# Input projection: every weight pair computed with plain block products in place of the seven-product scheme

A Trainium2 kernel in Tile, reviewed for correctness before it was run.

## The reference

~~~python
import jax, jax.numpy as jnp
from jax import lax
import numpy as np
D_MODEL = 2048
BATCH = 1
SEQ = 512
DEPTH = 1
DEC_BATCH = 8
DEC_SEQ = 4
PAST_LEN = 4096
PAGE_SIZE = 128
D_MIX = D_MODEL
W_A = D_MIX // 2
W_B = D_MIX - W_A
HGRN_EXPAND = 128
H_A = W_A // HGRN_EXPAND
DK = HGRN_EXPAND
DV = W_A // H_A
CONV_W = 3
N_META = 16
CHUNK = 64
EPS = 1e-6
F_FLOOR = 1e-30
SPLITS = (W_A, W_A, W_A, W_A, W_B, W_B, W_B, W_B)
D_IN = sum(SPLITS)
kernel_name = "hymba_hgrn2_shortconv_decode_step"
def rmsnorm(x, w):
    xf = x.astype(jnp.float32)
    y = xf * lax.rsqrt(jnp.mean(xf * xf, axis=-1, keepdims=True) + EPS)
    return (y * w.astype(jnp.float32)).astype(x.dtype)
def hgrn_chunk(S, inp):
    q, k, g, v = inp
    L = q.shape[1]
    G = jnp.cumsum(g, axis=1)
    causal = jnp.tril(jnp.ones((L, L), dtype=bool))[None, :, :, None, None]
    diff = G[:, :, None] - G[:, None, :]
    decay = jnp.where(causal, jnp.exp(jnp.minimum(diff, 0.0)), 0.0)
    A = jnp.sum(q[:, :, None] * k[:, None] * decay, axis=-1)
    o = (jnp.einsum('btsh,bshv->bthv', A, v)
         + jnp.einsum('bthk,bhkv->bthv', q * jnp.exp(G), S))
    G_last = G[:, -1]
    S_new = (jnp.exp(G_last)[..., None] * S
             + jnp.einsum('bshk,bshv->bhkv', k * jnp.exp(G_last[:, None] - G), v))
    return S_new, o
def hgrn_prompt(q, k, g, v):
    Bn = q.shape[0]
    S0 = jnp.zeros((Bn, H_A, DK, DV), jnp.float32)
    S, o_meta = hgrn_chunk(S0, (q[:, :N_META], k[:, :N_META], g[:, :N_META], v[:, :N_META]))
    def to_chunks(a):
        r = a[:, N_META:]
        n = r.shape[1] // CHUNK
        return r.reshape(Bn, n, CHUNK, *r.shape[2:]).swapaxes(0, 1)
    S, o_rest = lax.scan(hgrn_chunk, S, (to_chunks(q), to_chunks(k), to_chunks(g), to_chunks(v)))
    o_rest = o_rest.swapaxes(0, 1).reshape(Bn, -1, H_A, DV)
    return jnp.concatenate([o_meta, o_rest], axis=1), S
def short_conv(u, buf, w):
    T = u.shape[1]
    pad = jnp.concatenate([buf.astype(u.dtype), u], axis=1)
    y = sum(w[j] * pad[:, j:j + T] for j in range(CONV_W))
    return y, pad[:, -(CONV_W - 1):]
def mixer_layer(h, l, S0, buf, prompt, w_in, conv_w, lb_param, hgrn_norm_w, w_out,
                pre_norm_w, post_norm_w):
    Bn, T, _ = h.shape
    hn = rmsnorm(h, pre_norm_w[l])
    proj = jnp.einsum('btd,de->bte', hn, w_in[l]).astype(jnp.float32)
    q, fz, i, za, bg, cg, xt, zb = jnp.split(proj, list(np.cumsum(SPLITS)[:-1]), axis=-1)
    lb_w = jax.nn.softmax(lb_param.astype(jnp.float32), axis=0)
    lb_all = jnp.cumsum(lb_w, axis=0) - lb_w[0]
    lb = lb_all[l].reshape(H_A, DK)
    fz = fz.reshape(Bn, T, H_A, DK)
    f = lb + (1.0 - lb) * jax.nn.sigmoid(fz)
    log_f = jnp.log(jnp.maximum(f, F_FLOOR))
    k = (1.0 - lb) * jax.nn.sigmoid(-fz)
    q = q.reshape(Bn, T, H_A, DK)
    v = i.reshape(Bn, T, H_A, DV)
    if prompt:
        o, S = hgrn_prompt(q, k, log_f, v)
    else:
        S, o = hgrn_chunk(S0.astype(jnp.float32), (q, k, log_f, v))
    o = rmsnorm(o, hgrn_norm_w[l]).reshape(Bn, T, W_A) * jax.nn.silu(za)
    if prompt:
        buf = jnp.zeros((Bn, CONV_W - 1, W_B), jnp.float32)
    c, new_buf = short_conv(cg * xt, buf, conv_w[l].astype(jnp.float32))
    yb = bg * c * jax.nn.silu(zb)
    mix = jnp.einsum('bte,ed->btd', jnp.concatenate([o, yb], axis=-1).astype(h.dtype), w_out[l])
    h = h + rmsnorm(mix, post_norm_w[l])
    return h, S, new_buf
def setup_inputs(seed: int = 0) -> dict:
    key = jax.random.key(seed)
    ks = jax.random.split(key, 12)
    f32 = jnp.float32
    return {
        "x_prompt": jax.random.normal(ks[0], (BATCH, SEQ, D_MODEL), f32),
        "x_sample": jax.random.normal(ks[1], (DEC_BATCH, DEC_SEQ, D_MODEL), f32),
        "state_hgrn": 0.5 * jax.random.normal(ks[2], (DEPTH, DEC_BATCH, H_A, DK, DV), f32),
        "state_conv": jax.random.normal(ks[3], (DEPTH, DEC_BATCH, CONV_W - 1, W_B), f32),
        "meta_tokens": jax.random.normal(ks[4], (N_META, D_MODEL), f32),
        "w_in": jax.random.normal(ks[5], (DEPTH, D_MODEL, D_IN), f32) * D_MODEL ** -0.5,
        "conv_w": jax.random.normal(ks[6], (DEPTH, CONV_W, W_B), f32) * CONV_W ** -0.5,
        "lb_param": 0.5 * jax.random.normal(ks[7], (DEPTH, H_A * DK), f32),
        "hgrn_norm_w": 1.0 + 0.02 * jax.random.normal(ks[8], (DEPTH, DV), f32),
        "w_out": jax.random.normal(ks[9], (DEPTH, D_MIX, D_MODEL), f32) * D_MIX ** -0.5,
        "pre_norm_w": 1.0 + 0.02 * jax.random.normal(ks[10], (DEPTH, D_MODEL), f32),
        "post_norm_w": 1.0 + 0.02 * jax.random.normal(ks[11], (DEPTH, D_MODEL), f32),
    }
def reference(x_prompt, x_sample, state_hgrn, state_conv, meta_tokens, w_in, conv_w, lb_param,
              hgrn_norm_w, w_out, pre_norm_w, post_norm_w):
    Bp = x_prompt.shape[0]
    meta = jnp.broadcast_to(meta_tokens[None].astype(x_prompt.dtype), (Bp, N_META, D_MODEL))
    hp = jnp.concatenate([meta, x_prompt], axis=1)
    hs = x_sample
    Sp_list, bp_list, Ss_list, bs_list = [], [], [], []
    for l in range(DEPTH):
        hp, Sp, bp = mixer_layer(hp, l, None, None, True, w_in, conv_w, lb_param, hgrn_norm_w,
                                 w_out, pre_norm_w, post_norm_w)
        hs, Ss, bs = mixer_layer(hs, l, state_hgrn[l], state_conv[l], False, w_in, conv_w,
                                 lb_param, hgrn_norm_w, w_out, pre_norm_w, post_norm_w)
        Sp_list.append(Sp.astype(x_prompt.dtype))
        bp_list.append(bp.astype(x_prompt.dtype))
        Ss_list.append(Ss.astype(state_hgrn.dtype))
        bs_list.append(bs.astype(state_conv.dtype))
    y_prompt = hp[:, N_META:]
    y_sample = hs
    new_hgrn_prompt = jnp.stack(Sp_list)
    new_conv_prompt = jnp.stack(bp_list)
    new_hgrn_sample = jnp.stack(Ss_list)
    new_conv_sample = jnp.stack(bs_list)
    return (y_prompt, y_sample, new_hgrn_prompt, new_conv_prompt, new_hgrn_sample, new_conv_sample)
_drawn_inputs = setup_inputs
def setup_inputs(seed=0):
    import zlib
    import numpy as np
    out = dict(_drawn_inputs(seed))
    spreads = {}
    factors = {}
    for name, (base, spread) in spreads.items():
        noise = np.random.default_rng([zlib.crc32(name.encode()), seed]).standard_normal(out[name].shape)
        drawn = base * np.exp(spread * noise) if base else spread * noise
        out[name] = __import__('jax').numpy.asarray(drawn.astype(out[name].dtype))
    for name, factor in factors.items():
        out[name] = (out[name] * factor).astype(out[name].dtype)
    return out
~~~

## The kernel before

This version passed the check below.

Parts that the change does not touch are left out, as marked.

~~~python
from contextlib import ExitStack
import concourse.bass as bass
import concourse.tile as tile
from concourse import mybir
from concourse.masks import make_identity
from concourse._compat import with_exitstack
F32 = mybir.dt.float32
F32R = mybir.dt.float32r
F16 = mybir.dt.float16
BF16 = mybir.dt.bfloat16
I32 = mybir.dt.int32
U8 = mybir.dt.uint8
AF = mybir.ActivationFunctionType
ALU = mybir.AluOpType
AX = mybir.AxisListType
PSUM = bass.MemoryType.PSUM
P = 128
D = 2048
KT = D // P
SEQ = 512
NM = 16
NB = 8
TS = 4
NS = NB * TS
H = 8
LS = NM
L0 = NM + NS
TOK = NM + NS + SEQ
NOUT = NS + SEQ
W = SEQ // 2
MS = SEQ
EPS = 1e-6
FLOOR = 1e-30
KC = 8
TH = TOK // 2
LEVELS = (1, 2, 4, 8, 16, 32, 64)
KI = (0, 2, 1, 3)
QI = (2, 0, 3, 1)
EARLY = 7
PAIRS = ((1, 2, 0), (0, 3, 8), (5, 6, 6), (4, 7, 8))
PLAIN = 2
MAGIC = float(0x5F3759DF + (14 << 23))
EXP = 0x7F800000
class _InOrder:
    def __init__(self, tc, eng):
        self.tc, self.eng = tc, eng
    def __getattr__(self, name):
        op = getattr(self.eng, name)
        return lambda *a, **k: self.tc.keep_in_program_order(op(*a, **k))
@with_exitstack
def hymba_kernel(
# ... lines 52 to 56 left out
):
    nc = tc.nc
    V, A, G, T = (_InOrder(tc, e) for e in (nc.vector, nc.scalar, nc.gpsimd, nc.tensor))
    const = ctx.enter_context(tc.tile_pool(name="const", bufs=1))
    wpool = ctx.enter_context(tc.tile_pool(name="wpool", bufs=1))
    mixp = ctx.enter_context(tc.tile_pool(name="mixp", bufs=1))
    ps_mm = ctx.enter_context(tc.tile_pool(name="ps_mm", bufs=3, space=PSUM))
    mid = ExitStack()
    ps_lv = mid.enter_context(tc.tile_pool(name="ps_lv", bufs=2, space=PSUM))
    ps_o = mid.enter_context(tc.tile_pool(name="ps_o", bufs=1, space=PSUM))
    ps_tr = mid.enter_context(tc.tile_pool(name="ps_tr", bufs=2, space=PSUM))
    xin = ExitStack()
    xpool = xin.enter_context(tc.tile_pool(name="xpool", bufs=1, side="right"))
    XN = ("b11", "b21", "b22", "t1", "t2", "t3", "t4")
    xo = {n: xpool.tile([P, 2, KC, TH], F16, name=f"x_{n}") for n in XN}
    big = mixp.tile([P, KT * TOK], F32, name="big")
    bf = big.rearrange("p (h k t) -> p h k t", h=2, k=KT)
    flat = big[:, 0:KT * NOUT]
    mixf = flat.rearrange("p (e t) -> p e t", e=KT)
    att = ExitStack()
    awide = att.enter_context(tc.tile_pool(name="awide", bufs=1))
    b12 = [awide.tile([P, KC, TH], F16, name=f"b12_{i}", tag=t) for i, t in enumerate(("s0", "vbd"))]
    def xop(n):
        if n == "b12":
            return b12
        return [xo[n][:, i] for i in range(2)]
    pre = ExitStack()
    xr = pre.enter_context(tc.tile_pool(name="xr", bufs=1))
    xs = xr.tile([56, D], F32, name="xs")
    xp = [xr.tile([P, D], F32, name=f"xp{i}") for i in range(4)]
    ident = const.tile([P, P], F32, name="ident")
    make_identity(nc, ident)
    epst = const.tile([P, 1], F32, name="epst")
    V.memset(epst, EPS)
    mask = const.tile([P, 8, W], U8, name="mask")
    bm = const.tile([3 * NS, NB], F32, name="bm")
    cst = const.tile([P, 8, 18], F32, name="cst")
    lbp = xr.tile([8, P], F32, name="lbp")
    wpr = xr.tile([16, P], F32, name="wpr")
    rest = const.tile([32, P], F32, name="rest")
# ... lines 97 to 100 left out
    NP = len(units) // 2
    raws = {}
    ws = {}
    sws = {}
    wts = {}
    def wide(t):
        return t.rearrange("p (k two) e -> p k (two e)", two=2)
    def load_w(p, key):
        i, j = int(key[0]) - 1, int(key[1]) - 1
        raw = wpool.tile([P, KC, P], F32, name=f"raw{key}_{p}", tag="raw", bufs=6)
        c0 = units[2 * p + i]
        src = w2d[j * KC * P:(j + 1) * KC * P, c0:c0 + P]
        nc.sync.dma_start(raw, src.rearrange("(k p) e -> p k e", p=P))
        raws[p, key] = raw
    def load_pair(p):
        if p < NP:
            for key in ("11", "21", "22", "12"):
                load_w(p, key)
        elif p < NP + 4:
            load_to(2 * (p - NP) + 2)
    nld = npr = 0
    def load_to(n):
        nonlocal nld
        while nld < min(n, KT):
            for kc in range(KT // KC):
                raw = wpool.tile([P, KC, P], F32, name=f"rawo_{nld}_{kc}", tag="raw", bufs=6)
                dp, c = divmod(nld * 2 + kc, 4)
                src = w_out[0][c * SEQ:(c + 1) * SEQ, dp * W:(dp + 1) * W]
                nc.sync.dma_start(wide(raw), src.rearrange("(k p) e -> p k e", p=P))
                raws.setdefault(nld, []).append(raw)
            nld += 1
    def prep_to(n):
        nonlocal npr
        load_to(n)
        while npr < min(n, KT):
            for kc in range(KT // KC):
                raw = raws[npr][kc]
                wh = wpool.tile([P, KC, P], F32R, name=f"wh_{npr}_{kc}", tag="w", bufs=8)
                wl = wpool.tile([P, KC, P], F32R, name=f"wl_{npr}_{kc}", tag="w", bufs=8)
                A.copy(wh, raw)
                V.tensor_tensor(wl, raw, wh.bitcast(F32), op=ALU.subtract)
                wts.setdefault(npr, []).append((wh, wl))
            raws.pop(npr)
            npr += 1
    xsm = x_sample.rearrange("b t d -> (b t) d").rearrange("(g h r) d -> h g r d", h=2, r=8)
# ... lines 146 to 162 left out
    par = const.tile([P, P], F32, name="par")
# ... lines 164 to 170 left out
    warm = ps_mm.tile([P, SEQ], F32, name="warm", tag="mm")
    def keep_busy(n):
        for _ in range(n):
            T.matmul(warm[:, 0:P], ident, ident, start=True, stop=True)
    keep_busy(8)
    pt = ps_o.tile([P, SEQ], F32, name="pt_pre", tag="o")
    def cw(j, c):
        return par[:, 64 + j * 8 + c:64 + j * 8 + c + 1]
    ssp = const.tile([P, 5, 2], F32, name="ssp")
    rst = const.tile([P, 3, 5], F32, name="rst")
    onesb = const.tile([P, P], BF16, name="onesb")
    ones = xr.tile([P, P], F32, name="ones")
    ones_r = const.tile([P, P], F32R, name="ones_r")
    V.memset(ones, 1.0)
    V.tensor_copy(ones_r, ones)
    V.tensor_copy(onesb, ones)
    V.memset(ssp, 1.0)
    junk = [wpool.tile([P, KC * P], BF16, name=f"junk{i}", tag="junk", bufs=1) for i in range(1)][0]
    junk2 = xo["t4"].rearrange("p h k t -> p (h k t)")[:, 0:KC * P].bitcast(BF16)
    def power(dst, src, magic):
        V.tensor_scalar(dst.bitcast(I32), src.bitcast(I32), 1, None, op0=ALU.logical_shift_right)
        V.tensor_scalar(dst.bitcast(I32), dst.bitcast(I32), -1.0, magic, op0=ALU.mult, op1=ALU.add)
        V.tensor_scalar(dst.bitcast(I32), dst.bitcast(I32), EXP, None, op0=ALU.bitwise_and)
    def scale_of_tokens():
        t = par[:, 116:117]
        T.transpose(pt[:, 0:16], wpr, ident[0:16, 0:16])
        V.tensor_copy(wpre, pt[:, 0:16])
        V.tensor_reduce(t, wpre, axis=AX.X, op=ALU.max, apply_absolute_value=True)
        V.tensor_tensor(t, t, t, op=ALU.mult)
        T.transpose(pt[0:1, 128:256], t, ident)
        m = par[0:1, 117:118]
        V.tensor_reduce(m, pt[0:1, 128:256], axis=AX.X, op=ALU.max)
        T.matmul(pt[:, 256:257], ones[0:1, :], m, start=True, stop=True)
        power(sxk[:, 0:1], pt[:, 256:257], float(0x5F3759DF + (8 << 23)))
        V.tensor_scalar(wsc, wpre, sxk[:, 0:1], None, op0=ALU.mult)
        V.tensor_scalar(sxk[:, 1:2], sxk[:, 0:1].bitcast(I32), -1.0, float(381 << 23), op0=ALU.mult, op1=ALU.add)
    def squares(p, keys):
        t = sws.setdefault(p, wpool.tile([P, 8], F32, name=f"sq_{p}", tag="sq", bufs=4))
        for key in keys:
            c = ("11", "12", "21", "22").index(key)
            A.activation(junk, raws[p, key].rearrange("p k e -> p (k e)"), AF.Square, accum_out=t[:, c:c + 1])
    def scale_of_weights(p, cols=(0, 4), tag="tr"):
        t = sws[p]
        sb = wpool.tile([P, 1], BF16, name=f"sb_{p}_{cols[0]}", tag="sb", bufs=3)
        sc = wpool.tile([P, 3], F32, name=f"sc_{p}_{cols[0]}", tag="sc", bufs=4)
# ... lines 216 to 218 left out
        ps = pool.tile([P, SEQ], F32, name=f"pss_{p}_{cols[0]}", tag=tag)
        T.matmul(ps[:, 0:1], onesb, sb, start=True, stop=True)
        power(sc[:, 0:1], ps[:, 0:1], MAGIC)
        V.tensor_scalar(sc[:, 1:2].bitcast(I32), sc[:, 0:1].bitcast(I32), -1.0, sxk[:, 1:2], op0=ALU.mult, op1=ALU.add)
        G.tensor_scalar(sc[:, 2:3], sc[:, 1:2], -1.0, None, op0=ALU.mult)
        return sc
    scs = {}
    def split_w(p, key, raw):
        w = wpool.tile([P, 2, KC, P], F16, name=f"w{key}_{p}", tag="w", bufs=8)
        s = scs[p][int(key[0] == "2")][:, 0:1]
        A.activation(w[:, 0], raw, AF.Copy, scale=s)
        V.scalar_tensor_tensor(w[:, 1].rearrange("p k e -> p (k e)"), raw.rearrange("p k e -> p (k e)"), s,
                               w[:, 0].rearrange("p k e -> p (k e)"), op0=ALU.mult, op1=ALU.subtract)
        ws[p, key] = w
    def sum_w(p, key, a, b, into=None):
        t = into if into is not None else wpool.tile([P, KC, P], F32, name=f"{key}_{p}", tag="ssum", bufs=2)
        G.tensor_tensor(t, a, b, op=ALU.add)
        raws[p, key] = t
    def prep_steps(p):
        r = lambda key: raws[p, key]
        if p < PLAIN:
            yield lambda: squares(p, ("11", "21"))
            yield lambda: squares(p, ("22", "12"))
            yield lambda: scs.__setitem__(p, [scale_of_weights(p)] * 2)
            for key in ("11", "21", "22", "12"):
                yield lambda key=key: split_w(p, key, r(key))
            return
        def s0():
            squares(p, ("11", "21", "22", "12"))
            sum_w(p, "s1", r("21"), r("22"))
        def s1():
            scs[p] = [scale_of_weights(p)] * 2
            sum_w(p, "s2", r("s1"), r("11"))
            split_w(p, "11", r("11"))
        def s2():
            split_w(p, "s1", r("s1"))
            sum_w(p, "s3", r("21"), r("11"), into=r("21"))
        def s3():
            split_w(p, "s2", r("s2"))
            sum_w(p, "s4", r("s2"), r("12"))
        def s4():
            split_w(p, "12", r("12"))
        def s5():
            split_w(p, "s3", r("s3"))
        def s6():
            split_w(p, "s4", r("s4"))
            split_w(p, "22", r("22"))
        yield from (s0, s1, s2, s3, s4, s5, s6)
    side = {"gen": None, "every": 0, "n": 0}
    def start(gen, every):
        side.update(gen=gen, every=every, n=0)
    def finish_side():
        while side["gen"] is not None:
            if next(side["gen"], 0) == 0:
                side["gen"] = None
    def tick():
        side["n"] += 1
        if side["gen"] is not None and side["n"] % side["every"] == 0:
            if next(side["gen"], 0) == 0:
                side["gen"] = None
    def mmk(o, w, x, k, off, first, last, onto=False):
        xh, xl = (t[:, k, off:TH] for t in x)
        T.matmul(o, w[:, 0, k, :], xh, start=first, stop=False, skip_group_check=onto)
        T.matmul(o, w[:, 0, k, :], xl, start=False, stop=False, skip_group_check=onto)
        T.matmul(o, w[:, 1, k, :], xh, start=False, stop=last, skip_group_check=onto)
    def mmtile(name, off):
        return ps_mm.tile([P, SEQ], F32, name=name, tag="mm")[:, 0:TH - off]
    def product(o, p, key, xn, off, first, last):
        w, x = ws[p, key], xop(xn)
        for k in range(KC):
            mmk(o, w, x, k, off, first and k == 0, last and k == KC - 1, p >= PLAIN and not first)
            tick()
    def put(p, i, dst, o, add=None):
        c = scs[p][i]
        if add is None:
            A.activation(dst, o, AF.Copy, scale=c[:, 1:2])
        elif i == 0:
            V.scalar_tensor_tensor(dst, o, c[:, 1:2], add, op0=ALU.mult, op1=ALU.add)
        else:
            V.scalar_tensor_tensor(dst, o, c[:, 2:3], add, op0=ALU.mult, op1=ALU.subtract)
    def pair(p, off, sink, extra=()):
        n = TH - off
        load_pair(p + 2)
        nxt = list(prep_steps(p + 1)) if p + 1 < NP else [lambda: None] * 5 + [lambda: prep_to(1), lambda: prep_to(2)]
        step, extra = iter(nxt), iter(extra)
        if p < PLAIN:
            for hf in range(2):
                xa, xb = (("b11", "b21"), ("b12", "b22"))[hf]
                for i, a in enumerate(("1", "2")):
                    o = mmtile(f"mm{p}_{hf}_{i}", off)
                    for key, xn, st, en in ((a + "1", xa, True, False), (a + "2", xb, False, True)):
                        next(step, lambda: None)()
                        next(extra, lambda: None)()
                        product(o, p, key, xn, off, st, en)
                    sink(i, hf, o, None)
            for key in ("11", "12", "21", "22"):
                ws.pop((p, key))
            return
        aa = mmtile(f"ma{p}", off)
        cc = mmtile(f"mc{p}", off)
        bb = mmtile(f"mb{p}", off)
        s1, s2, s15 = (ev.tile([P, TH], F32, name=f"{t}_{p}", tag=t)[:, 0:n] for t in ("e1", "e2", "e15"))
        plan = (
            ("11", "b11", aa, True, True, lambda: put(p, 0, s1, aa)),
            ("s1", "t1", cc, True, True, lambda: put(p, 0, s15, cc, s1)),
            ("s2", "t2", bb, True, True, lambda: put(p, 0, s2, bb, s1)),
            ("12", "b21", aa, False, True, lambda: sink(0, 0, aa, None)),
            ("s3", "t3", bb, False, True, lambda: sink(1, 1, bb, s15)),
            ("s4", "b22", cc, False, True, lambda: sink(0, 1, cc, s2)),
            ("22", "t4", bb, False, True, lambda: sink(1, 0, bb, s1)),
        )
        for key, xn, o, st, en, then in plan:
            next(step)()
            product(o, p, key, xn, off, st, en)
            then()
            ws.pop((p, key))
    def norm_x(x, n, i):
        s0, z, r = rst[:n, 0, i:i + 1], rst[:n, 1, i:i + 1], rst[:n, 2, i:i + 1]
        A.activation(junk[:n], x[:, 0:D // 2], AF.Square, accum_out=ssp[:n, i, 0:1])
        V.scalar_tensor_tensor(junk2[:n], x[:, D // 2:D], 1.0, x[:, D // 2:D], op0=ALU.mult,
                               op1=ALU.mult, accum_out=ssp[:n, i, 1:2])
        V.tensor_tensor(s0, ssp[:n, i, 0:1], ssp[:n, i, 1:2], op=ALU.add)
        A.activation(r, s0, AF.Sqrt, bias=epst[0:n], scale=1.0 / D)
        V.tensor_scalar(z, s0, -0.5 / D, -0.5 * EPS, op0=ALU.mult, op1=ALU.add)
        V.reciprocal(r, r)
        V.scalar_tensor_tensor(z, r, z, r, op0=ALU.mult, op1=ALU.mult)
        V.scalar_tensor_tensor(r, z, 1.5, r, op0=ALU.add, op1=ALU.mult)
        for c in range(2):
            c = slice(c * D // 2, (c + 1) * D // 2)
            V.tensor_scalar(x[:, c], x[:, c], r, None, op0=ALU.mult)
    def turn_x(hf, k):
        pool, tag = ((ps_tr, "tr"), (ps_lv, "lv"))[k % 2]
        ps = pool.tile([P, SEQ], F32, name=f"xt{hf}_{k}", tag=tag)[:, 0:TH]
        ks = slice(k * P, (k + 1) * P)
        a = 32 * hf
        T.transpose(ps[:, 0:24], xs[a:a + 24, ks], ident[a:a + 24, a:a + 24])
        for b in range(2):
            T.transpose(ps[:, 24 + b * P:24 + (b + 1) * P], xp[2 * hf + b][:, ks], ident)
        A.activation(bf[:, hf, k, :], ps, AF.Copy, scale=wsc[:, k:k + 1])
        if k % 2:
            n = f"b{1 + k // KC}{1 + hf}"
            kk = slice((k - 1) % KC, (k - 1) % KC + 2)
            h, l = xop(n)
            G.tensor_copy(h[:, kk], bf[:, hf, k - 1:k + 1])
            V.tensor_tensor(l[:, kk], bf[:, hf, k - 1:k + 1], h[:, kk], op=ALU.subtract)
    def t_steps():
        b11, b21, b12_, b22 = (bf[:, hf, KC * j:KC * j + KC] for hf in range(2) for j in range(2))
        def do(n, dst, a, b, op, eng, sign, c):
            c = slice(4 * c, 4 * c + 4)
            d = dst[:, c].rearrange("p k t -> p (k t)")
            h, l = (t[:, c].rearrange("p k t -> p (k t)") for t in xop(n))
            eng.tensor_tensor(d, a[:, c].rearrange("p k t -> p (k t)"), b[:, c].rearrange("p k t -> p (k t)"), op=op)
            A.activation(h, d, AF.Copy, scale=sign)
            V.scalar_tensor_tensor(l, d, sign, h, op0=ALU.mult, op1=ALU.subtract)
        for args in (("t1", b11, b11, b12_, ALU.subtract, G, 1.0), ("t3", b12_, b22, b12_, ALU.subtract, G, 1.0),
                     ("t2", b22, b22, b11, ALU.add, V, -1.0), ("t4", b21, b22, b21, ALU.subtract, V, 1.0)):
            for c in range(2):
                yield lambda args=args, c=c: do(*args, c)
    scale_of_tokens()
    norm_x(xs, 56, 0)
    norm_x(xp[0], P, 1)
    squares(0, ("11",))
    keep_busy(8)
    norm_x(xp[1], P, 2)
    squares(0, ("12",))
    sc0 = scale_of_weights(0, (0, 2))
    scs[0] = [sc0, None]
    split_w(0, "11", raws[0, "11"])
    load_pair(1)
    f0 = [mmtile(f"mm0_{j}", 0) for j in range(3)]
    def plain(o, a, hf, k):
        xn = f"b{1 + k // KC}{1 + hf}"
        mmk(o, ws[0, f"{a}{1 + k // KC}"], xop(xn), k % KC, 0, k == 0, k == KT - 1)
    LAG = 4
    for k in range(KT + LAG):
        if k < KT:
            turn_x(0, k)
        if k == 3:
            split_w(0, "12", raws[0, "12"])
        if k == 6:
            norm_x(xp[2], P, 3)
        if k >= LAG:
            plain(f0[0], "1", 0, k - LAG)
    squares(0, ("21", "22"))
    scs[0][1] = scale_of_weights(0, (2, 4))
    split_w(0, "21", raws[0, "21"])
    norm_x(xp[3], P, 4)
    split_w(0, "22", raws[0, "22"])
    for k in range(KT):
        plain(f0[1], "2", 0, k)
        if k >= 4:
            turn_x(1, k - 4)
        if k == 2:
            lt = ps_o.tile([P, SEQ], F32, name="pt_lb", tag="o")
            T.transpose(lt[:, 32:40], lbp, ident[0:8, 0:8])
            V.tensor_copy(lb, lt[:, 32:40])
    maskf = wpool.tile([P, 8, P], F32, name="maskf", tag="raw", bufs=6)
    scr = wpool.tile([NB * 2, 1024], F32, name="scr", tag="raw", bufs=6)
# ... lines 417 to 420 left out
    for k in range(KT):
        if k < 4:
            turn_x(1, 12 + k)
        if k in (4, 8, 12):
            next(steps1)()
        plain(f0[2], "1", 1, k)
    V, A, G, T = nc.vector, nc.scalar, nc.gpsimd, nc.tensor
    lbm = const.tile([P, 8], F32, name="lbm")
    lbe = const.tile([P, 8], F32, name="lbe")
    V.tensor_tensor(lbm, lb, lb, op=ALU.max)
    V.tensor_tensor(lbm, lb, lbm, op=ALU.subtract)
    A.activation(lbe, lbm, AF.Sigmoid)
    A.activation(lbm, lbm, AF.Sigmoid, scale=-1.0)
    V.reciprocal(lbm, lbm)
    V.tensor_tensor(lbe, lbe, lbm, op=ALU.mult)
    V.reciprocal(lbm, lbe)
    V.tensor_tensor(lbe, lbe, lbm, op=ALU.mult)
    V.tensor_tensor(lb, lbe, lbe, op=ALU.subtract)
    V.tensor_scalar(oml, lb, -1.0, 1.0, op0=ALU.mult, op1=ALU.add)
    V.tensor_copy(mask[:, :, 0:P], maskf)
    V.tensor_copy(mask[:, :, P:W], maskf)
    cbuf = const.tile([P, 8, 16], F32, name="cbuf")
    pt = ps_o.tile([P, SEQ], F32, name="pt_rest", tag="o")
# ... lines 444 to 449 left out
    ev = xin.enter_context(tc.tile_pool(name="ev", bufs=1, side="right"))
    work = att.enter_context(tc.tile_pool(name="work", bufs=1))
    a_t = work.tile([P, 2 * W + P], F32, name="a_t")
    as_t = work.tile([NS, NS], F32, name="as_t")
    q_m = work.tile([P, 320], F32R, name="q_m")
    fold = work.tile([2 * NS, NS], F32, name="fold")
    half = work.tile([2 * NS, 2], F32, name="half")
    ssq = work.tile([P, 5], F32, name="ssq")
    for t in (a_t, as_t):
        G.memset(t, 0.0)
    A.activation(q_m, ident[:, 0:1].to_broadcast([P, 320]), AF.Copy, scale=0.0)
    V.tensor_tensor(fold, ident[0:2 * NS, 0:NS], ident[0:2 * NS, NS:2 * NS], op=ALU.add)
    V.tensor_reduce(half, bm[0:2 * NS].rearrange("p (b two) -> p two b", two=2),
                    axis=mybir.AxisListType.X, op=ALU.add)
    G.memset(ssq, 1.0)
    def tl(name, n, bufs=1, p=P, dt=F32, pool=None):
        return (pool or work).tile([p, n], dt, name=name, tag=name, bufs=bufs)
    def pairs(t, m):
        return (t[:, 0:2 * (m + W)].rearrange("p (two s) -> p two s", two=2)[:, :, 0:W]
                .rearrange("p two (n q) -> p n two q", q=2 * m)[:, :, :, 0:m])
    def halves(t, m):
        return t.rearrange("p (n two m) -> p n two m", two=2, m=m)
    def spread(t, n, m):
        return t.rearrange("p two (n o) -> p n two o", o=1).to_broadcast([P, n, 2, m])
    def sequence(t, hf, off, ms, q_order=False):
        e, od = (W, 0) if q_order else (0, W)
        n = 3 if off == 0 else 2
        m = t[:, ms:ms + 16 * n].rearrange("p (g h r) -> p g h r", h=2, r=8)[:, :, hf, :]
        r = t[:, od + P * hf:od + P * hf + P]
        yield m, slice(0, 8 * n), 8
        yield t[:, e + P * hf:e + P * hf + P], slice(8 * n, 8 * n + P), None
        yield r[:, ::-1], slice(8 * n + P, 8 * n + 2 * P), None
    def put_sequence(p, i, t, hf, off, ms, o, add, q_order=False):
        for d, c, r in sequence(t, hf, off, ms, q_order):
            def cut(s):
                s = s[:, c]
                return s.rearrange("p (g r) -> p g r", r=r) if r else s
            put(p, i, d, cut(o), cut(add) if add is not None else None)
    def two(t):
        return t.rearrange("p (h t) -> p h t", h=2)
    def head(h, p0, first=None):
        f = tl("f", 640)
        vt = tl("vt", 624)
        def fi(i, hf, o, add):
            put_sequence(p0, i, (f, vt)[i], hf, 0, MS, o, add)
        if first:
            fi(0, 0, first[0], None)
            fi(1, 0, first[1], None)
            o = mmtile("mm0_3", 0)
            for k in range(KT):
                if k % 4 == 0:
                    next(steps1)()
                plain(o, "2", 1, k)
                if k == 2:
                    fi(0, 1, first[2], None)
            for key in ("11", "12", "21", "22"):
                ws.pop((0, key))
            fi(1, 1, o, None)
        else:
            pair(p0, 0, fi)
        A.copy(
            vt[:, MS + L0:624].rearrange("p (r t) -> p r t", r=2),
# ... lines 512 to 515 left out
        def qz(i, hf, o, add):
            nonlocal q
            if i == 0:
                if q is None:
                    finish_side()
                    q = tl("q", 640)
                put_sequence(p0 + 1, i, q, hf, 8, MS, o, add, True)
            else:
                put(p0 + 1, i, two(g)[:, hf], o, add)
                zs = ev.tile([P, TH - 8], F32, name="zs", tag="xt")
                A.activation(zs, two(g)[:, hf], AF.Sigmoid)
                V.tensor_tensor(two(g)[:, hf], two(g)[:, hf], zs, op=ALU.mult)
        pair(p0 + 1, 8, qz, t_steps() if first else ())
        kb = tl("kb", 640)
        fu, ku = f[:, 0:MS + L0], kb[:, 0:MS + L0]
        A.activation(ku, fu, AF.Sigmoid, scale=-1.0)
        A.activation(fu, fu, AF.Sigmoid)
        V.tensor_scalar(fu, fu, oml[:, h:h + 1], lb[:, h:h + 1], op0=ALU.mult, op1=ALU.add)
        V.tensor_scalar(fu, fu, FLOOR, None, op0=ALU.max)
        V.tensor_scalar(ku, ku, oml[:, h:h + 1], None, op0=ALU.mult)
        start(attend(h, f, kb, q, vt, g), 6 if h == H - 1 else 10)
    def attend(h, f, kb, q, vt, g):
        s0 = awide.tile([P, NB, P], F32, name="s0", tag="s0")
        nc.gpsimd.dma_start(s0, state_hgrn[0, :, h].rearrange("b k v -> k b v"))
        vps = ps_tr.tile([P, SEQ], F32, name="vps", tag="tr")
        for j in range(4):
            T.transpose(vps[:, j * P:(j + 1) * P], vt[:, j * P:(j + 1) * P], ident)
        v = tl("v", SEQ)
        A.copy(v, vps)
        yield
        vps2 = ps_tr.tile([P, SEQ], F32, name="vps2", tag="tr")
        T.transpose(vps2[0:NM, 0:P], vt[:, MS:MS + NM], ident)
# ... lines 548 to 554 left out
        V.tensor_tensor(vh[NS:2 * NS], vps2[NS:2 * NS, P:2 * P], vh[NS:2 * NS].bitcast(F32),
                        op=ALU.subtract)
        def sums(a, b, n, shaped, tag):
            pd = work.tile([P, n], F32, name="pd", tag=tag, bufs=2 if tag == "kc" else 1)
            hl = awide.tile([P, NB * P], F32R, name="vbd", tag="vbd")
            hi, lo = hl[:, 0:n], hl[:, n:2 * n]
            V.tensor_tensor(shaped(pd), a, b, op=ALU.mult)
            A.copy(hi, pd)
            V.tensor_tensor(lo, pd, hi.bitcast(F32), op=ALU.subtract)
            yield
            ps = ps_lv.tile([P, SEQ], F32, name="lv0", tag="lv")
            T.matmul(ps[:, 0:n], ones_r, hi, start=True, stop=False)
            T.matmul(ps[:, 0:n], ones_r, lo, start=False, stop=True)
            return ps
        def level_s(li, m):
            pss = ps_tr.tile([P, SEQ], F32, name="lvs", tag="tr")[0:NS, 0:NS]
            T.matmul(pss, kb[:, MS + NM:MS + L0], q[:, MS:MS + NS], start=True, stop=True)
            mk = mask[0:NS, li, 0:NS]
            if m:
                V.copy_predicated(halves(as_t, m)[:, :, 1, :], halves(mk, m)[:, :, 1, :],
                                  halves(pss, m)[:, :, 1, :])
            else:
                V.copy_predicated(as_t, mk, pss)
        def swap(t):
            return t[:, 0:SEQ].rearrange("p (h c) -> p h c", h=2)
        ps = yield from sums(swap(kb)[:, ::-1, :], swap(q), SEQ, swap, "kt")
        V.copy_predicated(
            a_t[:, 0:SEQ].rearrange("p (r c) -> p r c", c=P),
# ... lines 583 to 594 left out
        def split_states(r):
            hl = awide.tile([P, NB * P], F32R, name="vbd", tag="vbd")
            src = s0[:, 4 * r:4 * r + 4, :].rearrange("p b v -> p (b v)")
            A.copy(hl[:, 0:SEQ], src)
            G.tensor_tensor(hl[:, SEQ:2 * SEQ], src, hl[:, 0:SEQ].bitcast(F32), op=ALU.subtract)
            s0r.append(hl)
        def old_states(r):
            hl = s0r[r]
            ps = ps_tr.tile([P, SEQ], F32, name="pss", tag="tr")
            for i in range(2):
                c = (2 * r + i) * 2 * NS
                hi, lo = (hl[:, a + i * W:a + (i + 1) * W] for a in (0, SEQ))
                if i:
                    T.matmul(ps[0:NS, 0:W], q_m[:, c:c + NS], lo, start=False, stop=False)
                T.matmul(ps[0:2 * NS, 0:W], q_m[:, c:c + 2 * NS], hi, start=(i == 0), stop=(i == 1))
                if i == 0:
                    T.matmul(ps[0:NS, 0:W], q_m[:, c:c + NS], lo, start=False, stop=False)
            for i in range(2):
                o = ps[0:2 * NS, i * P:(i + 1) * P]
                if r == 0 and i == 0:
                    V.tensor_scalar(sel, o, half[:, 0:1], None, op0=ALU.mult)
                else:
                    V.scalar_tensor_tensor(sel, o, half[:, i:i + 1], sel, op0=ALU.mult, op1=ALU.add)
        p4 = None
        pm = f
        for li, m in enumerate(LEVELS):
            n = W // (2 * m)
            if m == 1:
                ps = yield from sums(pairs(kb, 1)[:, :, ::-1, :], pairs(q, 1), W, lambda t: halves(t, 1), "kc")
            else:
                kc = tl("kc", W, bufs=2)
                A.copy(halves(kc, m), pairs(kb, m))
                yield
                ps = ps_lv.tile([P, SEQ], F32, name="lv", tag="lv")
                for j in range(2):
                    T.matmul(ps[:, j * P:(j + 1) * P], kc[:, j * P:(j + 1) * P],
                             pairs(q, m)[:, j * n // 2:(j + 1) * n // 2], start=True, stop=True)
            if m in (8, 16):
                old_states(m // 16)
# ... lines 634 to 643 left out
            if m <= 8:
                e = MS + (L0 if m <= 2 else NM)
                kv = halves(kb[:, MS:e], m)[:, :, 0, :]
                pv = pm[:, MS // m:e // m].rearrange("p (n two) -> p n two", two=2)
# ... lines 648 to 655 left out
            if 2 * m == TS:
# ... lines 657 to 662 left out
                V.tensor_copy(qh, qs)
                V.tensor_tensor(ql, qs, qh.bitcast(F32), op=ALU.subtract)
                p4 = pn[:, (MS + NM) // TS:(MS + L0) // TS]
            pm = pn
        p128 = pm
        yield
        kps = ps_tr.tile([P, SEQ], F32, name="kps", tag="tr")
        for j in range(4):
# ... lines 671 to 673 left out
        kps2 = ps_tr.tile([P, SEQ], F32, name="kps2", tag="tr")
# ... lines 675 to 680 left out
        V.tensor_tensor(kh[2 * NS:3 * NS], kps2[2 * NS:3 * NS, P:2 * P],
                        kh[2 * NS:3 * NS].bitcast(F32), op=ALU.subtract)
        st = work.tile([P, 5, P], F32, name="st", tag="st", bufs=1)
        yield
        dm = ps_tr.tile([P, SEQ], F32, name="dm", tag="tr")
        T.matmul(dm[:, 0:P], ktm, vm, start=True, stop=True)
        V.tensor_copy(st[:, 0, :], dm[:, 0:P])
        ds = ps_tr.tile([P, SEQ], F32, name="ds", tag="tr")
        for j in range(4):
            c = slice(j * P, (j + 1) * P)
            T.matmul(ds[:, c], kt[:, c], v[:, c], start=True, stop=True)
        for j in range(4):
            i = KI[j]
            V.scalar_tensor_tensor(st[:, j + 1, :], st[:, j, :], p128[:, i:i + 1],
                                   ds[:, i * P:(i + 1) * P], op0=ALU.mult, op1=ALU.add)
        nc.gpsimd.dma_start(ns_hgrn_p[0, 0, h], st[:, 4, :])
        yield
        po = ps_o.tile([P, SEQ], F32, name="po", tag="o")
# ... lines 699 to 703 left out
        sq = work.tile([P, 640], F32, name="sq", tag="kt")
        A.activation(sq[:, 0:SEQ], po, AF.Square)
        yield
        pso = ps_tr.tile([P, SEQ], F32, name="pso", tag="tr")
# ... lines 708 to 730 left out
        vbd = awide.tile([P, NB * P], F32R, name="vbd", tag="vbd")[0:3 * NS]
# ... lines 732 to 736 left out
        for i in range(2):
            yield
            dss = ps_tr.tile([P, SEQ], F32, name="dss", tag="tr")
# ... lines 740 to 745 left out
        mps = ps_tr.tile([P, SEQ], F32, name="mps", tag="tr")
# ... lines 747 to 755 left out
        mps2 = ps_tr.tile([P, SEQ], F32, name="mps2", tag="tr")
# ... lines 757 to 763 left out
    def conv(c, p0):
# ... lines 765 to 767 left out
        us = ev.tile([P, NB, 6], F32, name="us", tag="us", bufs=1)
# ... lines 769 to 802 left out
        gz = ev.tile([P, NOUT], F32, name="gz", tag="cs")
        def bz(i, hf, o, add):
# ... lines 805 to 807 left out
            elif i == 0:
                t = ev.tile([P, TH - 8], F32, name="bg", tag="xt")
                put(p0 + 1, i, t, o, add)
                V.tensor_tensor(yh, yh, t, op=ALU.mult)
            else:
                put(p0 + 1, i, gh, o, add)
                zs = ev.tile([P, TH - 8], F32, name="zs", tag="xt")
# ... lines 815 to 828 left out
    ps_x = ctx.enter_context(tc.tile_pool(name="ps_x", bufs=4, space=PSUM))
    ps_y = ctx.enter_context(tc.tile_pool(name="ps_y", bufs=1, space=PSUM))
    opa = ctx.enter_context(tc.tile_pool(name="opa", bufs=1))
    mh = [opa.tile([P, NOUT], F32R, name=f"mh{e}") for e in range(EARLY)]
    ml = [opa.tile([P, NOUT], F32R, name=f"ml{e}") for e in range(EARLY)]
# ... lines 834 to 839 left out
    op = ctx.enter_context(tc.tile_pool(name="op", bufs=1, side="right"))
    mh += [op.tile([P, NOUT], F32R, name=f"mh{e}") for e in range(EARLY, KT)]
    ml += [op.tile([P, NOUT], F32R, name=f"ml{e}") for e in range(EARLY, KT)]
    for e in range(EARLY, KT):
        split(e)
    cso = op.tile([18, SEQ], F32, name="cso", tag="wpo", bufs=2)
    cso2 = op.tile([18, SEQ], F32, name="cso2", tag="wpo", bufs=2)
    def conv_state(i, t):
        pc = ps_y.tile([P, SEQ], F32, name="pc", tag="y")
# ... lines 849 to 854 left out
    yts = [wpool.tile([P, KC, P], F32, name=f"yts{i}", tag="ssum", bufs=2).rearrange("p k e -> p (k e)")[0:NS]
           for i in range(2)]
    RT = [(0, NS)] + [(NS + i * P, NS + (i + 1) * P) for i in range(4)]
# ... lines 858 to 862 left out
    ROWS_A = (1, 2, 0)
    SA = NS + W
    ND = D // W
    acc = op.tile([P, 5, ND], F32, name="acc")
    V.memset(acc, 0.0)
    fin = op.tile([P, 4, 5], F32, name="fin")
    xs_ = {}
    def load_res(i):
        a, b = RT[i]
        t = op.tile([P, D], F32, name="xres", tag="xres", bufs=4)
# ... lines 873 to 878 left out
    def load_wpo(g):
        wpo = op.tile([P, SEQ], F32, name="wpo", tag="wpo", bufs=2)
# ... lines 881 to 901 left out
    def take_feat(o):
        yT = op.tile([P, SA], F32, name="yT", tag="yT", bufs=4)
        A.copy(yT, o)
        yTs.append(yT)
    def take(o, dp, i):
        n = RT[i][1] - RT[i][0]
        ys = yt_of(i, slice(dp * W, (dp + 1) * W))
        jk = op.tile([P, W], F32, name="jk", tag="jk", bufs=2)
# ... lines 910 to 913 left out
    def turn_y(i, dp, ts, where=(ps_y, "y")):
        a, b = RT[i]
        n = b - a
        pt = where[0].tile([P, SEQ], F32, name="yps", tag=where[1])[0:n, 0:W]
# ... lines 918 to 930 left out
    def load_res0():
        for c in (0, D // 2):
            t = wpool.tile([P, KC, P], F32, name="xres0", tag="raw", bufs=6).rearrange("p k e -> p (k e)")[0:NS]
# ... lines 934 to 940 left out
    CUTS = {
# ... lines 942 to 947 left out
    ORD = (0, 2, 1), (0, 2, 1, 3)
# ... lines 949 to 976 left out
    STORES = ((1, 0), (1, 1), (2, 0), (1, 2), (2, 1), (0, 0), (2, 2), (0, 1), (2, 3))
    for dp in range(ND):
# ... lines 979 to 981 left out
        for j in range(4 * dp, 4 * dp + 4):
            pool, tag = ((ps_mm, "mm"), (ps_x, "x"))[j % 7 >= 3]
            oo.append(pool.tile([P, SEQ], F32, name="omm", tag=tag))
# ... lines 985 to 1024 left out
_INS = ['x_prompt', 'x_sample', 'state_hgrn', 'state_conv', 'meta_tokens', 'w_in', 'conv_w',
        'lb_param', 'hgrn_norm_w', 'w_out', 'pre_norm_w', 'post_norm_w']
_OUTS = [((1, 512, 2048), 'float32'), ((8, 4, 2048), 'float32'), ((1, 1, 8, 128, 128), 'float32'),
# ... lines 1028 to 1038 left out
def kernel(**inputs):
# ... lines 1040 to 1048 left out
    for name, a in given:
        arrays[f"in_{name}_dram"] = a
        args.append(nc.dram_tensor(f"in_{name}_dram", a.shape, _mybir.dt.from_np(a.dtype), kind="ExternalInput").ap())
    for i, (shape, dtype) in enumerate(_OUTS):
        dt = _mybir.dt.from_np(_np.dtype(dtype))
        args.append(nc.dram_tensor(f"out_{i}_dram", shape, dt, kind="ExternalOutput").ap())
# ... lines 1055 to 1059 left out
~~~

## The change

The earlier kernel computed its first two projection pairs as eight direct block products, and every later pair with a seven-product Strassen-style scheme that needs token sums t1 to t4 and weight sums s1 to s4. This version drops the scheme and runs all pairs through the direct path: four outputs, each accumulated from two block products in one PSUM tile. The sum operands, their preparation steps and the three staging tiles go away, which frees SBUF and removes GpSimd and Vector work. The scratch that used to borrow x_t4 becomes its own small tile.

~~~diff
--- before.py
+++ after.py
@@ -37,9 +37,8 @@
 KI = (0, 2, 1, 3)
 QI = (2, 0, 3, 1)
 EARLY = 7
 PAIRS = ((1, 2, 0), (0, 3, 8), (5, 6, 6), (4, 7, 8))
-PLAIN = 2
 MAGIC = float(0x5F3759DF + (14 << 23))
 EXP = 0x7F800000
 class _InOrder:
     def __init__(self, tc, eng):
@@ -66,9 +65,9 @@
     ps_o = mid.enter_context(tc.tile_pool(name="ps_o", bufs=1, space=PSUM))
     ps_tr = mid.enter_context(tc.tile_pool(name="ps_tr", bufs=2, space=PSUM))
     xin = ExitStack()
     xpool = xin.enter_context(tc.tile_pool(name="xpool", bufs=1, side="right"))
-    XN = ("b11", "b21", "b22", "t1", "t2", "t3", "t4")
+    XN = ("b11", "b21", "b22")
     xo = {n: xpool.tile([P, 2, KC, TH], F16, name=f"x_{n}") for n in XN}
     big = mixp.tile([P, KT * TOK], F32, name="big")
     bf = big.rearrange("p (h k t) -> p h k t", h=2, k=KT)
     flat = big[:, 0:KT * NOUT]
@@ -185,9 +184,9 @@
     V.tensor_copy(ones_r, ones)
     V.tensor_copy(onesb, ones)
     V.memset(ssp, 1.0)
     junk = [wpool.tile([P, KC * P], BF16, name=f"junk{i}", tag="junk", bufs=1) for i in range(1)][0]
-    junk2 = xo["t4"].rearrange("p h k t -> p (h k t)")[:, 0:KC * P].bitcast(BF16)
+    junk2 = wpool.tile([P, KC * P], BF16, name="junk2", tag="junk2", bufs=1)
     def power(dst, src, magic):
         V.tensor_scalar(dst.bitcast(I32), src.bitcast(I32), 1, None, op0=ALU.logical_shift_right)
         V.tensor_scalar(dst.bitcast(I32), dst.bitcast(I32), -1.0, magic, op0=ALU.mult, op1=ALU.add)
         V.tensor_scalar(dst.bitcast(I32), dst.bitcast(I32), EXP, None, op0=ALU.bitwise_and)
@@ -229,42 +228,15 @@
         A.activation(w[:, 0], raw, AF.Copy, scale=s)
         V.scalar_tensor_tensor(w[:, 1].rearrange("p k e -> p (k e)"), raw.rearrange("p k e -> p (k e)"), s,
                                w[:, 0].rearrange("p k e -> p (k e)"), op0=ALU.mult, op1=ALU.subtract)
         ws[p, key] = w
-    def sum_w(p, key, a, b, into=None):
-        t = into if into is not None else wpool.tile([P, KC, P], F32, name=f"{key}_{p}", tag="ssum", bufs=2)
-        G.tensor_tensor(t, a, b, op=ALU.add)
-        raws[p, key] = t
     def prep_steps(p):
         r = lambda key: raws[p, key]
-        if p < PLAIN:
-            yield lambda: squares(p, ("11", "21"))
-            yield lambda: squares(p, ("22", "12"))
-            yield lambda: scs.__setitem__(p, [scale_of_weights(p)] * 2)
-            for key in ("11", "21", "22", "12"):
-                yield lambda key=key: split_w(p, key, r(key))
-            return
-        def s0():
-            squares(p, ("11", "21", "22", "12"))
-            sum_w(p, "s1", r("21"), r("22"))
-        def s1():
-            scs[p] = [scale_of_weights(p)] * 2
-            sum_w(p, "s2", r("s1"), r("11"))
-            split_w(p, "11", r("11"))
-        def s2():
-            split_w(p, "s1", r("s1"))
-            sum_w(p, "s3", r("21"), r("11"), into=r("21"))
-        def s3():
-            split_w(p, "s2", r("s2"))
-            sum_w(p, "s4", r("s2"), r("12"))
-        def s4():
-            split_w(p, "12", r("12"))
-        def s5():
-            split_w(p, "s3", r("s3"))
-        def s6():
-            split_w(p, "s4", r("s4"))
-            split_w(p, "22", r("22"))
-        yield from (s0, s1, s2, s3, s4, s5, s6)
+        yield lambda: squares(p, ("11", "21"))
+        yield lambda: squares(p, ("22", "12"))
+        yield lambda: scs.__setitem__(p, [scale_of_weights(p)] * 2)
+        for key in ("11", "21", "22", "12"):
+            yield lambda key=key: split_w(p, key, r(key))
     side = {"gen": None, "every": 0, "n": 0}
     def start(gen, every):
         side.update(gen=gen, every=every, n=0)
     def finish_side():
@@ -275,19 +247,19 @@
         side["n"] += 1
         if side["gen"] is not None and side["n"] % side["every"] == 0:
             if next(side["gen"], 0) == 0:
                 side["gen"] = None
-    def mmk(o, w, x, k, off, first, last, onto=False):
+    def mmk(o, w, x, k, off, first, last):
         xh, xl = (t[:, k, off:TH] for t in x)
-        T.matmul(o, w[:, 0, k, :], xh, start=first, stop=False, skip_group_check=onto)
-        T.matmul(o, w[:, 0, k, :], xl, start=False, stop=False, skip_group_check=onto)
-        T.matmul(o, w[:, 1, k, :], xh, start=False, stop=last, skip_group_check=onto)
+        T.matmul(o, w[:, 0, k, :], xh, start=first, stop=False)
+        T.matmul(o, w[:, 0, k, :], xl, start=False, stop=False)
+        T.matmul(o, w[:, 1, k, :], xh, start=False, stop=last)
     def mmtile(name, off):
         return ps_mm.tile([P, SEQ], F32, name=name, tag="mm")[:, 0:TH - off]
     def product(o, p, key, xn, off, first, last):
         w, x = ws[p, key], xop(xn)
         for k in range(KC):
-            mmk(o, w, x, k, off, first and k == 0, last and k == KC - 1, p >= PLAIN and not first)
+            mmk(o, w, x, k, off, first and k == 0, last and k == KC - 1)
             tick()
     def put(p, i, dst, o, add=None):
         c = scs[p][i]
         if add is None:
@@ -295,43 +267,22 @@
         elif i == 0:
             V.scalar_tensor_tensor(dst, o, c[:, 1:2], add, op0=ALU.mult, op1=ALU.add)
         else:
             V.scalar_tensor_tensor(dst, o, c[:, 2:3], add, op0=ALU.mult, op1=ALU.subtract)
-    def pair(p, off, sink, extra=()):
+    def pair(p, off, sink):
         n = TH - off
         load_pair(p + 2)
         nxt = list(prep_steps(p + 1)) if p + 1 < NP else [lambda: None] * 5 + [lambda: prep_to(1), lambda: prep_to(2)]
-        step, extra = iter(nxt), iter(extra)
-        if p < PLAIN:
-            for hf in range(2):
-                xa, xb = (("b11", "b21"), ("b12", "b22"))[hf]
-                for i, a in enumerate(("1", "2")):
-                    o = mmtile(f"mm{p}_{hf}_{i}", off)
-                    for key, xn, st, en in ((a + "1", xa, True, False), (a + "2", xb, False, True)):
-                        next(step, lambda: None)()
-                        next(extra, lambda: None)()
-                        product(o, p, key, xn, off, st, en)
-                    sink(i, hf, o, None)
-            for key in ("11", "12", "21", "22"):
-                ws.pop((p, key))
-            return
-        aa = mmtile(f"ma{p}", off)
-        cc = mmtile(f"mc{p}", off)
-        bb = mmtile(f"mb{p}", off)
-        s1, s2, s15 = (ev.tile([P, TH], F32, name=f"{t}_{p}", tag=t)[:, 0:n] for t in ("e1", "e2", "e15"))
-        plan = (
-            ("11", "b11", aa, True, True, lambda: put(p, 0, s1, aa)),
-            ("s1", "t1", cc, True, True, lambda: put(p, 0, s15, cc, s1)),
-            ("s2", "t2", bb, True, True, lambda: put(p, 0, s2, bb, s1)),
-            ("12", "b21", aa, False, True, lambda: sink(0, 0, aa, None)),
-            ("s3", "t3", bb, False, True, lambda: sink(1, 1, bb, s15)),
-            ("s4", "b22", cc, False, True, lambda: sink(0, 1, cc, s2)),
-            ("22", "t4", bb, False, True, lambda: sink(1, 0, bb, s1)),
-        )
-        for key, xn, o, st, en, then in plan:
-            next(step)()
-            product(o, p, key, xn, off, st, en)
-            then()
+        step = iter(nxt)
+        for hf in range(2):
+            xa, xb = (("b11", "b21"), ("b12", "b22"))[hf]
+            for i, a in enumerate(("1", "2")):
+                o = mmtile(f"mm{p}_{hf}_{i}", off)
+                for key, xn, st, en in ((a + "1", xa, True, False), (a + "2", xb, False, True)):
+                    next(step, lambda: None)()
+                    product(o, p, key, xn, off, st, en)
+                sink(i, hf, o, None)
+        for key in ("11", "12", "21", "22"):
             ws.pop((p, key))
     def norm_x(x, n, i):
         s0, z, r = rst[:n, 0, i:i + 1], rst[:n, 1, i:i + 1], rst[:n, 2, i:i + 1]
         A.activation(junk[:n], x[:, 0:D // 2], AF.Square, accum_out=ssp[:n, i, 0:1])
@@ -360,21 +311,8 @@
             kk = slice((k - 1) % KC, (k - 1) % KC + 2)
             h, l = xop(n)
             G.tensor_copy(h[:, kk], bf[:, hf, k - 1:k + 1])
             V.tensor_tensor(l[:, kk], bf[:, hf, k - 1:k + 1], h[:, kk], op=ALU.subtract)
-    def t_steps():
-        b11, b21, b12_, b22 = (bf[:, hf, KC * j:KC * j + KC] for hf in range(2) for j in range(2))
-        def do(n, dst, a, b, op, eng, sign, c):
-            c = slice(4 * c, 4 * c + 4)
-            d = dst[:, c].rearrange("p k t -> p (k t)")
-            h, l = (t[:, c].rearrange("p k t -> p (k t)") for t in xop(n))
-            eng.tensor_tensor(d, a[:, c].rearrange("p k t -> p (k t)"), b[:, c].rearrange("p k t -> p (k t)"), op=op)
-            A.activation(h, d, AF.Copy, scale=sign)
-            V.scalar_tensor_tensor(l, d, sign, h, op0=ALU.mult, op1=ALU.subtract)
-        for args in (("t1", b11, b11, b12_, ALU.subtract, G, 1.0), ("t3", b12_, b22, b12_, ALU.subtract, G, 1.0),
-                     ("t2", b22, b22, b11, ALU.add, V, -1.0), ("t4", b21, b22, b21, ALU.subtract, V, 1.0)):
-            for c in range(2):
-                yield lambda args=args, c=c: do(*args, c)
     scale_of_tokens()
     norm_x(xs, 56, 0)
     norm_x(xp[0], P, 1)
     squares(0, ("11",))
@@ -524,9 +462,9 @@
                 put(p0 + 1, i, two(g)[:, hf], o, add)
                 zs = ev.tile([P, TH - 8], F32, name="zs", tag="xt")
                 A.activation(zs, two(g)[:, hf], AF.Sigmoid)
                 V.tensor_tensor(two(g)[:, hf], two(g)[:, hf], zs, op=ALU.mult)
-        pair(p0 + 1, 8, qz, t_steps() if first else ())
+        pair(p0 + 1, 8, qz)
         kb = tl("kb", 640)
         fu, ku = f[:, 0:MS + L0], kb[:, 0:MS + L0]
         A.activation(ku, fu, AF.Sigmoid, scale=-1.0)
         A.activation(fu, fu, AF.Sigmoid)
~~~

## The check

The check is the build for the chip, then a run in the instruction-level simulator with its race detector on. The run must end, and the outputs must be finite and agree with the reference within bounds. The ways it can end:

A. it passes
B. a data race: two accesses to the same memory (SBUF, PSUM or DRAM) that nothing orders, a PSUM bank conflict among them
C. a semaphore race: a wait that different increments can meet, or an increment or clear that is not ordered with a wait and can change what the wait sees
D. deadlock or hang: instructions wait on each other for ever, whether the build finds the cycle, the simulator stops, or the run times out
E. NaN or inf turns up in an output or on the way
F. wrong values: finite, but they differ from the reference by more than the check allows
G. a read of memory that was never written or still holds another tile's data, or an access out of bounds
H. the build refuses the kernel: no space, an operand or instruction that the hardware rules do not allow, or a check of the builder such as low-precision accumulation
I. the chip stops the program with an error

## The review, before the run

**Least trusted place: the lifetime of `b12`.** It is not in `xpool` with the other operands. It is built as `b12 = [awide.tile([P, KC, TH], F16, name=f"b12_{i}", tag=t) for i, t in enumerate(("s0", "vbd"))]`, in a pool with `bufs=1`. `attend` takes the same two slots:

- `s0 = awide.tile([P, NB, P], F32, name="s0", tag="s0")`
- `hl = awide.tile([P, NB * P], F32R, name="vbd", tag="vbd")`, in `sums` and `split_states`, and again late for the sample states.

Before the change this loan was sound. Only pairs 0 and 1 took the direct path, and the seven-product plan names b11, t1, t2, b21, t3, b22 and t4, never b12. The last read of `b12` was in pair 1, and `start(attend(...))` for head 0 comes after that pair.

Now every pair after pair 0 runs `xa, xb = (("b11", "b21"), ("b12", "b22"))[hf]`, so `b12` is read for hf=1 in every one of them. The 8192 columns make 64 blocks, so 32 pairs. A tile is released only after all its accessors, so both slots stay held until the last pair's matmuls.

**Can the scheduler finish all `b12` reads before head 0's attention?**
- Head 0's `A.copy(hi, pd)` is the first write of a vbd tile. It waits for `b12[1]`. The DMA into `s0` waits for `b12[0]` likewise.
- `lv0` needs `hi`. Tiles of tag "lv" are first written in code order, so every later level matmul waits behind `lv0`, and those matmuls read `q`.
- `q = tl("q", 640)` has one buffer. Head 1's `q`, written from its second pair, needs head 0's `q` released.
- That pair's first output therefore cannot leave PSUM. The "mm" tag has three slots and each pair needs four outputs in turn. Allowing `g` and the second half's `q` to be evicted as far as possible, the (0,0) and (0,1) outputs still have nowhere to go, and following pairs exhaust the slots.
- Later matmuls that read `b12` then never run, so `b12` is never released.

The cycle is: `b12` release → later pairs → `q` and mm slots → head 0 attention → vbd slot → `b12` release. Reordering cannot break it, because each edge is a data dependency, a slot or the code order of first writes within a tag. Slot assignment happens during the build, so the cycle should show there. Stale bytes would appear only if the slot were handed over early, which release after all accessors forbids.

**Checked and found safe**
- PSUM accumulation: each `o` opens with `first and k == 0` and closes with `last and k == KC - 1`. One group per tile, so `skip_group_check` is not needed.
- Steps: `prep_steps` yields seven and `pair` asks for eight with a default. The final list also has seven entries, so `prep_to(2)` still runs.
- Weights: tag "w" has 8 buffers at four tiles per pair. `ws.pop` covers the four keys made. Raw tiles rotate as they did in pairs 0 and 1.
- `put` always gets `add=None` and uses the positive scale `c[:, 1:2]`. `put_sequence` accepts None.
- Sink order changes to (0,0), (1,0), (0,1), (1,1). `fi` and `qz` already took this order for the first head. The visible part of `bz` works by half.
- `junk2` is a [P, 1024] BF16 tile in `wpool`, 2 KiB per partition. Removing four x tiles frees 4 × 8960 bytes, so space is not the problem.
- `bf` is no longer overwritten by `t_steps`. Its remaining uses precede the `mixf` writes on the same tracked tile.
- Numerics: direct fp16 hi/lo products avoid the cancellation of the seven-product sums, so error should not rise.

Moving `b12` into `xpool`, where t1 to t4 left ample room, would remove the conflict.

Chances: A 4%, B 1%, C 1%, D 82%, E 1%, F 2%, G 6%, H 3%, I 0%.

Forecast: D

## The result

The version deadlocked.

~~~text
DeadlockException: Deadlock detected!
Tile s0_1074 (needed by I-1075, InstDMACopy from kernel.py::477) is waiting for a slot of tag 's0' (without tag= or offset=, a tile's tag is its name) of pool 'awide' (bufs=1); all of that tag's slots are held by b12_0_86.
Tile vbd_1137 (needed by I-1139, InstTensorCopy from kernel.py::500) is waiting for a slot of tag 'vbd' (without tag= or offset=, a tile's tag is its name) of pool 'awide' (bufs=1); all of that tag's slots are held by b12_1_87.
Tile kc_1297 (needed by I-1298, InstTensorCopy from kernel.py::564) is waiting for a slot of tag 'kc' (without tag= or offset=, a tile's tag is its name) of pool 'work' (bufs=2); all of that tag's slots are held by kc_1241, pd_1185.
Tile raw22_5_1377 (needed by I-1378, InstDMACopy from kernel.py::112) is waiting for a slot of tag 'raw' of pool 'wpool' (bufs=6); all of that tag's slots are held by raw11_4_1029, raw11_5_1373, raw12_4_1035, raw21_4_1031, raw21_5_1375, raw22_4_1033.
Tile us_3499 (needed by I-3500, InstTensorCopy from kernel.py::707) is waiting for a slot of tag 'us' (without tag= or offset=, a tile's tag is its name) of pool 'ev' (bufs=1); all of that tag's slots are held by us_2263.
If the tiles on a line above must be live at the same time, raise bufs= for their tag or give some of them another tag.
  line 993, in kernel: with _tile.TileContext(nc) as tc:
~~~

## The repair

A later version passed the same check. Against the failing version:

~~~diff
--- before.py
+++ after.py
@@ -60,30 +60,27 @@
     wpool = ctx.enter_context(tc.tile_pool(name="wpool", bufs=1))
     mixp = ctx.enter_context(tc.tile_pool(name="mixp", bufs=1))
     ps_mm = ctx.enter_context(tc.tile_pool(name="ps_mm", bufs=3, space=PSUM))
     mid = ExitStack()
     ps_lv = mid.enter_context(tc.tile_pool(name="ps_lv", bufs=2, space=PSUM))
     ps_o = mid.enter_context(tc.tile_pool(name="ps_o", bufs=1, space=PSUM))
     ps_tr = mid.enter_context(tc.tile_pool(name="ps_tr", bufs=2, space=PSUM))
     xin = ExitStack()
     xpool = xin.enter_context(tc.tile_pool(name="xpool", bufs=1, side="right"))
-    XN = ("b11", "b21", "b22")
+    XN = ("b11", "b21", "b12", "b22")
     xo = {n: xpool.tile([P, 2, KC, TH], F16, name=f"x_{n}") for n in XN}
     big = mixp.tile([P, KT * TOK], F32, name="big")
     bf = big.rearrange("p (h k t) -> p h k t", h=2, k=KT)
     flat = big[:, 0:KT * NOUT]
     mixf = flat.rearrange("p (e t) -> p e t", e=KT)
     att = ExitStack()
     awide = att.enter_context(tc.tile_pool(name="awide", bufs=1))
-    b12 = [awide.tile([P, KC, TH], F16, name=f"b12_{i}", tag=t) for i, t in enumerate(("s0", "vbd"))]
     def xop(n):
-        if n == "b12":
-            return b12
         return [xo[n][:, i] for i in range(2)]
     pre = ExitStack()
     xr = pre.enter_context(tc.tile_pool(name="xr", bufs=1))
     xs = xr.tile([56, D], F32, name="xs")
     xp = [xr.tile([P, D], F32, name=f"xp{i}") for i in range(4)]
     ident = const.tile([P, P], F32, name="ident")
     make_identity(nc, ident)
     epst = const.tile([P, 1], F32, name="epst")
     V.memset(epst, EPS)
~~~

## Which parts matter

Each of these was run through the same check:

- only the part of the repair at lines 69 to 69 (from `XN = ("b11", "b21", "b22")`) of the failing version: deadlocked, as before

## Why

The fault is a loan of two slots that the change turned from short to long. `b12` is made by `b12 = [awide.tile([P, KC, TH], F16, name=f"b12_{i}", tag=t) for i, t in enumerate(("s0", "vbd"))]`. It takes the only slot of tag `s0` and the only slot of tag `vbd`. Attention wants the same slots, for its state tile `s0` and for `hl` in `sums` and `split_states`.

Before the change, the last reads of `b12` were the direct products of pairs 0 and 1. The seven-product plan names no `b12`. Now every pair after pair 0 runs `xa, xb = (("b11", "b21"), ("b12", "b22"))[hf]`, so `b12` is read until the last pair.

**Code order.** `turn_x(1, k)` writes `b12` before pair 1. The first `start(attend(...))` follows pair 1. The tile names carry the pair: `raw12_4_1035` is loaded at the start of pair 2 and `raw11_5_1373` at the start of pair 3. Since numbers rise as the code is traced, `s0_1074` and `vbd_1137` belong to the first attention, inside pair 2. So the holder `b12` is written before the waiters, while its later reads come after them.

The first two lines of the message state this wait: `s0_1074` waits on `b12_0_86`, and `vbd_1137` on `b12_1_87`.

**Why the later reads cannot go first.** The message shows only part of this, and the rest is read from code.
- The four raw tiles of pair 4 are still held, together with two of pair 5, and `raw22_5_1377` waits. So pair 4's weights were never fully split.
- `split_w` needs `scale_of_weights(4)`, whose tile has tag `tr` by default. It is traced before the third product of pair 3, after 64 + 16 = 80 ticks.
- With `every` at 10, attention has advanced at least eight times by then. Six advances fall in pair 2: `s0`, `vbd_1137`, `pd_1185`, `kc_1241`, `kc_1297`, and one more.
- The seventh advance traces `old_states(0)`, whose `pss` is also a `tr` tile and needs `s0` and `vbd` data. Tiles of one tag are first written in code order, so the scale of pair 4 stands behind it.

The cycle closes: `b12` held, attention stopped, pair 4's weights unscaled, pair 4's reads of `b12` not run, `b12` held. The line that picks `pool` in `scale_of_weights` and parts of `attend` are left out, so the `tr` link is likely but not proved.

The `kc` line is a consequence. `pd_1185` waits for its copy into `vbd`, and the level matmuls of `kc_1241` stand behind `lv0`. What exactly blocks the `us` tile is not settled.

**Repair.** Adding `"b12"` to `XN` alone deadlocked as before. It only allocates `x_b12`, while `xop` still returns the borrowed pair. The cure is that entry together with deleting the `awide` list and the branch `if n == "b12":`. All operand reads then go to `xpool`, and `s0` and `vbd` serve attention only.

Dropping the deletions' partner, the `XN` entry, would leave `xo["b12"]` undefined (not run). Whether the unused `awide` list could stay, with only the branch removed, was not run. Nothing in the repair is unrelated. It removes the cause and does not merely silence the check.

## On a chip

No program would reach a chip, because the exception is raised while the kernel is being built, at `with _tile.TileContext(nc) as tc:`. This rests on the tool message; nothing shown tells what a chip would do if the slots were shared anyway.

## The review in hindsight

The forecast was right, and the deciding step was to ask where `b12` lives and how long it is now read: "It is not in `xpool` with the other operands." The two waits it named, `s0` on `b12[0]` and `vbd` on `b12[1]`, are the first two lines of the message. The remedy it offered is the one that passed.

The middle of its cycle is not borne out by the message. It closed the loop through `q = tl("q", 640)` and the three `mm` slots. That took the next head to follow the first closely, though the driver lines are left out, and the message lists no `q` or `mm` tile. It lists raw weight tiles of pairs 4 and 5.

A nearer link was visible: `scale_of_weights(p, cols=(0, 4), tag="tr")` names the same tag as `old_states`, so weight preparation likely queues behind attention. The line "Raw tiles rotate as they did in pairs 0 and 1" passed over this, since no attention ran beside those pairs.

## What to carry to other kernels

When a change makes one path serve all trips, look up the pool and tag of every operand that path reads. For a tile that borrows a `bufs=1` slot, check whether its last read still comes before the next user of that tag. If it does not, check whether the remaining reads depend on that next user through any other shared tag, such as a PSUM tag used by both weight preparation and attention. A repair must also redirect the accessor: here a new allocation alone left the deadlock as it was.
